# A change to a kernel

A Trainium2 kernel in raw Bass. Each change is traced through the code before it is run; then its result is given, and at the end why.

## The inputs

From the reference program:

~~~python
D_MODEL = 1024
BATCH = 1
SEQ = 256
DEPTH = 2
D_MIX = D_MODEL
ML_WIDTH = D_MIX // 2
ML_HEADS = 4
ML_HEAD_DIM = ML_WIDTH // ML_HEADS
RG_WIDTH = D_MIX - ML_WIDTH
RG_BLOCKS = 8
RG_BLOCK_DIM = RG_WIDTH // RG_BLOCKS
RG_C = 8.0
CONV_WIDTH = 4
CHUNK = 128
D_IN = 4 * ML_WIDTH + 2 * ML_HEADS + 2 * RG_WIDTH
D_FF_DENSE = ((8 * D_MODEL // 3 + 127) // 128) * 128
N_EXPERTS = 8
TOP_K = 2
D_FF_EXPERT = 7 * D_MODEL // 2
N_DENSE = (DEPTH + 1) // 2
N_MOE = DEPTH // 2
EPS = 1e-6
kernel_name = 'hybrid_mlstm_rglru_moe'
_drawn_inputs = setup_inputs
def setup_inputs(seed: int = 0) -> dict:
    key = jax.random.key(seed)
    ks = jax.random.split(key, 32)
    def nrm(k, shape, scale):
        return scale * jax.random.normal(k, shape, jnp.float32)
    def gain(k, shape):
        return 1.0 + 0.02 * jax.random.normal(k, shape, jnp.float32)
    f_bias = jnp.linspace(3.0, 6.0, ML_HEADS, dtype=jnp.float32)
    ml_b_if = jnp.concatenate([nrm(ks[3], (DEPTH, ML_HEADS), 0.1),
                               f_bias + nrm(ks[4], (DEPTH, ML_HEADS), 0.1)], axis=-1)
    u = jax.random.uniform(ks[10], (DEPTH, RG_WIDTH), jnp.float32, 0.9, 0.999)
    a0 = u ** (1.0 / RG_C)
    rg_lam = jnp.log(a0) - jnp.log1p(-a0)
    return {
        'x': nrm(ks[0], (BATCH, SEQ, D_MODEL), 1.0),
        'norm_mix_g': gain(ks[1], (DEPTH, D_MODEL)),
        'w_in': nrm(ks[2], (DEPTH, D_MODEL, D_IN), D_MODEL ** -0.5),
        'ml_b_if': ml_b_if,
        'ml_norm_g': gain(ks[5], (DEPTH, ML_WIDTH)),
        'rg_conv_w': nrm(ks[6], (DEPTH, CONV_WIDTH, RG_WIDTH), CONV_WIDTH ** -0.5),
        'rg_conv_b': nrm(ks[7], (DEPTH, RG_WIDTH), 0.01),
        'rg_w_a': nrm(ks[8], (DEPTH, RG_BLOCKS, RG_BLOCK_DIM, RG_BLOCK_DIM), RG_BLOCK_DIM ** -0.5),
        'rg_b_a': nrm(ks[9], (DEPTH, RG_WIDTH), 0.01),
        'rg_w_x': nrm(ks[11], (DEPTH, RG_BLOCKS, RG_BLOCK_DIM, RG_BLOCK_DIM), RG_BLOCK_DIM ** -0.5),
        'rg_b_x': nrm(ks[12], (DEPTH, RG_WIDTH), 0.01),
        'rg_lam': rg_lam,
        'rg_norm_g': gain(ks[13], (DEPTH, RG_WIDTH)),
        'w_out': nrm(ks[14], (DEPTH, D_MIX, D_MODEL), D_MIX ** -0.5),
        'norm_ffn_g': gain(ks[15], (DEPTH, D_MODEL)),
        'ffn_w_gate': nrm(ks[16], (N_DENSE, D_MODEL, D_FF_DENSE), D_MODEL ** -0.5),
        'ffn_w_up': nrm(ks[17], (N_DENSE, D_MODEL, D_FF_DENSE), D_MODEL ** -0.5),
        'ffn_w_down': nrm(ks[18], (N_DENSE, D_FF_DENSE, D_MODEL), D_FF_DENSE ** -0.5),
        'moe_w_router': nrm(ks[19], (N_MOE, D_MODEL, N_EXPERTS), D_MODEL ** -0.5),
        'moe_w_gate': nrm(ks[20], (N_MOE, N_EXPERTS, D_MODEL, D_FF_EXPERT), D_MODEL ** -0.5),
        'moe_w_up': nrm(ks[21], (N_MOE, N_EXPERTS, D_MODEL, D_FF_EXPERT), D_MODEL ** -0.5),
        'moe_w_down': nrm(ks[22], (N_MOE, N_EXPERTS, D_FF_EXPERT, D_MODEL), D_FF_EXPERT ** -0.5),
        'norm_final_g': gain(ks[23], (D_MODEL,)),
    }
def setup_inputs(seed=0):
    import zlib
    import numpy as np
    out = dict(_drawn_inputs(seed))
    spreads = {}
    factors = {'ml_norm_g': 2.922, 'rg_b_a': 21.59, 'rg_b_x': 10.694, 'norm_final_g': 8.479}
    for name, (base, spread) in spreads.items():
        noise = np.random.default_rng([zlib.crc32(name.encode()), seed]).standard_normal(out[name].shape)
        drawn = base * np.exp(spread * noise) if base else spread * noise
        out[name] = jnp.asarray(drawn.astype(out[name].dtype))
    for name, factor in factors.items():
        out[name] = (out[name] * factor).astype(out[name].dtype)
    return out
~~~

## The kernel

This version passes the check below. Parts that the changes do not touch are left out, as marked.

~~~python
from contextlib import ExitStack
import numpy as np
import concourse.bass as bass
from concourse import mybir
F32 = mybir.dt.float32
F32R = mybir.dt.float32r
I32 = mybir.dt.int32
U32 = mybir.dt.uint32
ALU = mybir.AluOpType
ACT = mybir.ActivationFunctionType
AX = mybir.AxisListType
P = 128
BANK = 512
RAW = 6
SPLIT = 3
UNIT = 2048
# ... lines 17 to 26 left out
def hybrid_kernel(nc, x, norm_mix_g, w_in, ml_b_if, ml_norm_g, rg_conv_w, rg_conv_b, rg_w_a, rg_b_a,
                  rg_w_x, rg_b_x, rg_lam, rg_norm_g, w_out, norm_ffn_g, ffn_w_gate, ffn_w_up,
                  ffn_w_down, moe_w_router, moe_w_gate, moe_w_up, moe_w_down, norm_final_g, out):
    _, S, D = x.shape
    LAYERS = w_in.shape[0]
    ML = ml_norm_g.shape[1]
    RG = rg_lam.shape[1]
# ... lines 34 to 39 left out
    TT = S // P
    KD = D // P
    KR = RG // P
    GB = rg_w_a.shape[2]
    CONV_PAD = TAPS - 1
    assert (LAYERS, TT, KD, KR, H, DH, E) == (2, 2, 8, 4, 4, P, 8)
    COLS = UNIT // KD
    MIX_UNITS = (4 * ML + 2 * RG) // COLS
    OUT_UNITS = D * D // (P * UNIT)
    FFN_STEPS = FD // COLS
    MIX0 = 0
    FFN0 = MIX0 + MIX_UNITS + OUT_UNITS
    MIX1 = FFN0 + 3 * FFN_STEPS
    MOE0 = MIX1 + MIX_UNITS + OUT_UNITS
    FB = FE // BANK
    ITEM_UNITS = 6 * FB
    OVER = E
    assert MIX_UNITS == 12 and OUT_UNITS == 4 and FFN_STEPS % 2 == 1 and ITEM_UNITS % RAW == 0
    with ExitStack() as ctx:
        def sb(name, shape, dt=F32):
            return ctx.enter_context(nc.sbuf_tensor(name, shape, dt))
# ... lines 61 to 76 stand in the diff
        small_lo = sb("small_lo", [P, SMALL + P], F32R)
        small_raw = sb("small_raw", [P, SMALL + P])
        smallT = sb("smallT", [E, S])
        ident = sb("ident", [P, P])
        tri = sb("tri", [P, P])
        ones = sb("ones", [P, P])
        last = sb("last", [P, P])
        acausal = sb("acausal", [P, P])
        iota = sb("iota", [P, P])
        block_a = sb("block_a", [P, KR, P])
        block_x = sb("block_x", [P, KR, P])
        gain_row = sb("gain_row", [P, D])
        if_bias = sb("if_bias", [P, LAYERS, 2 * H])
        arena = [sb(f"arena{i}", [P, 1024]) for i in range(10)]
        x_pad = sb("x_pad", [P, KR, S + CONV_PAD])
        PROWS = LAYERS * (2 * KD + (TAPS + 5) * KR)
        pcol = sb("pcol", [P, PROWS])
        sml = sb("sml", [P, 512])
        qT, kT, v_tok, sig_o, w_dec, decT, num_s, kwc, r_g, i_g = arena
        c4 = lambda t: t[:, :].rearrange("p (c h s) -> p c h s", c=TT, h=H)
        hv = lambda t: t.rearrange("p (h s) -> p h s", h=H)
        rv = lambda t: t[:, :].rearrange("p (k s) -> p k s", k=KR)
        hv4 = lambda bank: bank.rearrange("p (h s) -> p h s", h=H)
        num_s_half = lambda c: num_s[:, c * BANK:(c + 1) * BANK]
        kw_tok = kwc[:, 0:BANK].rearrange("p (h s) -> p h s", h=H)
        c_st = kwc[:, BANK:2 * BANK].rearrange("p (h s) -> p h s", h=H)
        xc = xn[:, 0, :].rearrange("p (k s) -> p k s", k=KR)
        gate_g = xn[:, 1, :].rearrange("p (k s) -> p k s", k=KR)
        silu_s = qT[:, :].rearrange("p (b n) -> p b n", b=2)
        hid = kT[:, :].rearrange("p (b n) -> p b n", b=2)
# ... lines 107 to 113 left out
        ssq, std, rstd = cols(TT), cols(TT), cols(TT)
# ... lines 115 to 155 left out
        ps = ctx.enter_context(nc.psum_tensor("ps", [P, 8, BANK], F32))
        SM = 2
        loaded = [sem(f"unit_loaded{i}") for i in range(RAW)]
        hi_done, lo_done = sem("unit_hi_done"), sem("unit_lo_done")
        used = sem("unit_used")
# ... lines 161 to 166 left out
        resid_ready, std_ready, xn_ready = sem("resid_ready"), sem("std_ready"), sem("xn_ready")
        xT_ps, u_hi_s, u_lo_s = sem("xT_in_psum"), sem("u_hi_s"), sem("u_lo_s")
        proj_out = sem("projection_evacuated")
        small_ps, smallT_s = sem("small_ps"), sem("smallT_s")
        acc_half = sem("acc_first_tile")
# ... lines 172 to 182 left out
        a_s, a2_s, sqrt_in, sqrt_out = sem("decay_s"), sem("decay_sq_s"), sem("sqrt_in"), sem("sqrt_out")
        ix_s, y_s = sem("gated_input_s"), sem("y_rg_raw_s")
# ... lines 185 to 198 left out
        def mix_cols(l, j):
            starts = [4 * ML + 2 * H, 0, ML, 2 * ML, 4 * ML + 2 * H + RG, 3 * ML]
            if j < MIX_UNITS:
                c = starts[j // 2] + COLS * (j % 2)
# ... lines 203 to 208 stand in the diff
                for w, t in ((rg_w_a, block_a), (rg_w_x, block_x)):
                    eng.dma_start(t[GB * h:GB * h + GB, :, GB * h:GB * h + GB],
# ... lines 211 to 213 left out
        def _(sp):
            def load(n, src, k, extra=0):
                if n >= RAW:
                    sp.wait_ge(lo_done, extra + (n - RAW + 1))
                sp.dma_start(unit3(raw[n % RAW], k), src).then_inc(loaded[n % RAW], 16)
            def mixer(l, base, first=0):
                for j in range(first, MIX_UNITS + OUT_UNITS):
                    load(base + j, mix_cols(l, j), KD if j < MIX_UNITS else 2)
            sp.dma_start(resid[:, :, :], x_v).then_inc(x_loaded, 16)
            mixer(0, MIX0)
            gate_v, up_v, down_v = deep(ffn_w_gate[0]), deep(ffn_w_up[0]), deep(ffn_w_down[0])
            load(FFN0, gate_v[:, :, 0:COLS], KD)
            load(FFN0 + 1, up_v[:, :, 0:COLS], KD)
            with sp.Fori(0, FFN_STEPS // 2) as it:
                for a in range(2):
                    n, i = FFN0 + 2 + 3 * a, it * 2 + (1 + a)
                    load(n, gate_v[:, :, bass.ds(i * COLS, COLS)], KD, it * 6)
                    load(n + 1, up_v[:, :, bass.ds(i * COLS, COLS)], KD, it * 6)
                    load(n + 2, down_v[:, bass.ds(it * 4 + 2 * a, 2), :], 2, it * 6)
            load(MIX1 - 1, down_v[:, 2 * FFN_STEPS - 2:2 * FFN_STEPS, :], 2)
            sp.wait_ge(gx_ps, 1)
            load_blocks(sp, 1)
            mixer(1, MIX1)
            sp.wait_ge(yml_s, LAYERS)
            sp.dma_start(gain_row[:, :], norm_final_g.partition_broadcast(P)).then_inc(final_loaded, 16)
            half = KD // 2
# ... lines 240 to 268 left out
            for t in range(TT):
                sp.dma_start(out_v[:, t, :], xn[:, t, :]).then_inc(out_s, 16)
            sp.wait_ge(out_s, 16 * TT)
        @block.gpsimd
        def _(pool):
# ... lines 274 to 292 left out
            for l in range(LAYERS):
                pool.wait_ge(conv_s, l + 1)
                pool.wait_ge(gx_read, l + 1)
                g.tensor_tensor(rv(i_g), rv(i_g), xc, ALU.mult).then_inc(ix_s, 1)
                pool.wait_ge(a_s, l + 1)
                g.tensor_tensor(kT[:, :], r_g[:, :], r_g[:, :], ALU.mult).then_inc(a2_s, 1)
                pool.wait_ge(y_s, l + 1)
                g.tensor_tensor(r_g[:, :], i_g[:, :], i_g[:, :], ALU.mult).then_inc(ysq_s, 1)
        @block.scalar
        def _(act):
# ... lines 303 to 311 stand in the diff
                        if t == 0:
                            act.wait_ge(x_loaded, 16)
                            act.wait_ge(consts_s, 1)
                    else:
                        act.wait_ge(resid_ready, 2 * m - 1 + t)
                    std_tile(t)
            def std_tile(t):
                act_own.after(act, a.activation(xn[:, t, :], resid[:, t, :], ACT.Square, accum_out=ssq[:, t:t + 1]))
                a.activation(std[:, t:t + 1], ssq[:, t:t + 1], ACT.Sqrt, bias=eps_c, scale=1.0 / D).then_inc(std_ready, 1)
            def norm_hi(m, l, which):
                act.wait_ge(pcol_s, 1)
                for b in range(4):
                    act.wait_ge(xT_ps, 4 * m + b + 1)
                    for k in (2 * b, 2 * b + 1):
                        ins = a.activation(u_hi[:, k, :], ps[:, 4 + b, (k % 2) * S:(k % 2) * S + S], ACT.Copy,
                                           scale=pc(l, which, k))
                    ins.then_inc(u_hi_s, 1)
            def mixer(l, base):
                if l == 0:
                    norm_std(0)
                    hi(base)
                    act.wait_ge(small_loaded, 16 * (3 + 2 * LAYERS))
                    act.wait_ge(small_zero, 1)
# ... lines 335 to 346 stand in the diff
                    tiles = bank.rearrange("p (k s) -> p k s", k=2)
                    by_tok = lambda t: t[:, :].rearrange("p (c n) -> p c n", c=TT)[:, :, second * COLS:(second + 1) * COLS]
                    if part == 0:
                        ins = a.copy(x_pad[:, 2 * second:2 * second + 2, CONV_PAD:], tiles)
                    elif part in (1, 2):
                        ins = a.copy((qT, kT)[part - 1][:, second * BANK:(second + 1) * BANK], bank)
                    elif part == 3:
                        ins = a.copy(by_tok(v_tok), tiles)
# ... lines 355 to 359 left out
                def recurrent_gate(out_t, bias):
                    for k in range(KR):
# ... lines 362 to 394 stand in the diff
                for c in range(TT):
                    act.wait_ge(dt_ps, 2 * l + c + 1)
                    ins = a.copy(decT[:, c * BANK:(c + 1) * BANK], ps[:, 4 + c, :])
                ins.then_inc(decT_s, 1)
                act.wait_ge(c_ps, l + 1)
                a.copy(c_st, ps[:, 3, :].rearrange("p (h s) -> p h s", h=H))
# ... lines 401 to 421 stand in the diff
            at = 0
# ... lines 423 to 426 left out
            sm = lambda i: small_raw[:, i * KD * E:(i + 1) * KD * E].rearrange("p (k n) -> p k n", k=KD)
# ... lines 428 to 435 left out
            mixer(0, MIX0)
            hi(FFN0)
            hi(FFN0 + 1)
            norm_std(1)
            norm_hi(1, 0, "ffn")
            def ffn_step(n, par, i, extra, turns, has_down):
                if has_down:
                    hi(n + 2, extra, turns)
                act.wait_ge(used, extra + n + 1)
# ... lines 445 to 448 left out
                hi(nxt, extra, turns)
                act.wait_ge(hid_s, i + 1)
                if has_down:
                    act.wait_ge(used, extra + n)
                a.copy(hid_hi[:, par, :], hid[:, par, :]).then_inc(hT_hi, 1)
# ... lines 454 to 475 left out
            with act.Fori(0, n_over + E) as j:
                ju, jt = j * ITEM_UNITS, j * (ITEM_UNITS // RAW)
                def silu(n, k, extra=0):
                    act.wait_ge(used, ju + extra + (n + 1))
                    act.wait_ge(mhid, j * FB + k)
                    a.activation(silu_s[:, 0, :], ps[:, 0, :], ACT.Silu).then_inc(msilu, 1)
                def hT(k):
                    act.wait_ge(mhT_ps, j * FB + k + 1)
                    a.copy(hid_hi[:, 0, :], ps[:, 2, :]).then_inc(mhT_hi, 1)
# ... lines 485 to 497 left out
                a.copy(slotT[:, :, :], ps[:, 7, 0:TT * P].rearrange("p (t s) -> p t s", t=TT)).then_inc(sT_s, 1)
# ... lines 499 to 514 left out
                for b in range(2):
                    act.wait_ge(used, ju + (MOE0 + ITEM_UNITS))
                    a.copy(y_hi[:, b * BANK:(b + 1) * BANK], ps[:, 3 + b, :]).then_inc(yh_s, 1)
# ... lines 518 to 521 left out
        def _(dve):
            v = nc.vector
            own = lambda ins: dve_own.after(dve, ins)
# ... lines 525 to 537 stand in the diff
                        ins = v.scalar_tensor_tensor(u_lo[:, k, :], ps[:, 4 + b, (k % 2) * S:(k % 2) * S + S],
                                                     pc(l, which, k), u_hi[:, k, :].bitcast(F32), ALU.mult, ALU.subtract)
                    ins.then_inc(u_lo_s, 1)
            def log1p(z, s_, s2, p):
                own(v.tensor_scalar(s_, z, 2.0, None, ALU.add))
                own(v.reciprocal(s_, s_))
# ... lines 544 to 546 left out
                for n in (13, 11, 9, 7, 5, 3):
                    own(v.scalar_tensor_tensor(p, p, 1.0 / n, s2, ALU.add, ALU.mult))
                own(v.scalar_tensor_tensor(p, p, 1.0, s_, ALU.add, ALU.mult))
# ... lines 550 to 555 stand in the diff
                    ins = v.tensor_tensor(r, ps[:, bank + 2 * t + h, :], r, ALU.add)
                ins.then_inc(resid_ready, 1)
# ... lines 558 to 574 stand in the diff
                                    bc(if_bias[:, l, :], 1, [P, TT, 2 * H]), ALU.add))
                ig, fg = z_if[:, :, 0:H], z_if[:, :, H:2 * H]
# ... lines 577 to 594 stand in the diff
                v.tensor_tensor(decT[:, :].rearrange("p (n s) -> p n s", s=P), bc(ident[:, :], 1, [P, TT * H, P]),
                                bc(r_in, 2, [P, TT * H, P]), ALU.mult).then_inc(diag_s, 1)
                dve.wait_ge(proj_out, l * MIX_UNITS + 2)
                for j in range(TAPS):
                    for k in range(KR):
                        row = x_pad[:, k, j:j + S]
                        tap = pc(l, "conv", j * KR + k)
                        if j == 0:
                            ins = v.tensor_scalar(xc[:, k, :], row, tap, pc(l, "conv_b", k), ALU.mult, ALU.add)
                        else:
                            ins = v.scalar_tensor_tensor(xc[:, k, :], row, tap, xc[:, k, :], ALU.mult, ALU.add)
# ... lines 606 to 612 stand in the diff
                own(ins)
                own(v.tensor_reduce(cmax, w_dec[:, :].rearrange("p (n s) -> p n s", s=P), AX.X, ALU.max))
# ... lines 615 to 621 stand in the diff
                own(v.tensor_tensor(m_run[:, H:2 * H], cmax[:, H:2 * H], m_prev, ALU.max))
                v.tensor_tensor(exp_in[:, 0:H], r_in[:, 0:H], sel_out[:, 0:H], ALU.subtract)
                v.tensor_tensor(exp_in[:, H:2 * H], m_prev, m_run[:, H:2 * H], ALU.subtract)
                v.scalar_tensor_tensor(exp_in[:, 2 * H:4 * H], b_cum, -1.0, m_run, ALU.mult,
# ... lines 626 to 632 stand in the diff
                    w = w_dec[:, c * BANK:(c + 1) * BANK]
                    ins = v.scalar_tensor_tensor(w, ps[:, 6 + c, :], float(DH) ** -0.5, w, ALU.mult, ALU.mult)
                ins.then_inc(dec_s, 1)
                dve.wait_ge(kt_ps, l + 1)
# ... lines 637 to 649 stand in the diff
                own(v.tensor_tensor(hv(num_s_half(1)), hv4(ps[:, 4, :]), bc(isc, 2, [P, H, P]), ALU.mult))
                v.tensor_tensor(num_s_half(1), ps[:, 7, :], num_s_half(1), ALU.add)
                own(v.tensor_tensor(den[:, H:2 * H], den[:, H:2 * H], qn, ALU.add))
                own(v.scalar_tensor_tensor(den, den, -1.0, den, ALU.mult, ALU.max))
                own(v.tensor_tensor(den, den, exp_out[:, 2 * H:4 * H], ALU.max))
                own(v.reciprocal(den, den))
                v.tensor_tensor(hv(num_s_half(0)), hv4(ps[:, 6, :]), bc(den[:, 0:H], 2, [P, H, P]), ALU.mult)
# ... lines 657 to 688 stand in the diff
                                    u_hi[:, 2 * b:2 * b + 2, :].bitcast(F32), ALU.subtract).then_inc(yT_lo, 1)
                lo(base + 16)
                dve.wait_ge(used, base + 14)
                for t in range(TT):
                    for h in range(2):
                        r = resid[:, t, h * BANK:(h + 1) * BANK]
# ... lines 695 to 710 stand in the diff
                dve.wait_ge(used, extra + (n + 2))
# ... lines 712 to 714 left out
                lo(nxt, extra)
                dve.wait_ge(hT_hi, i + 1)
                v.tensor_tensor(hid_lo[:, par, :], hid[:, par, :], hid_hi[:, par, :].bitcast(F32),
                                ALU.subtract).then_inc(hT_lo, 1)
                lo(nxt + 1, extra)
            ffn_step(FFN0, 0, 0, 0, False)
# ... lines 721 to 733 stand in the diff
            def slots(q):
# ... lines 735 to 752 left out
            v.tensor_tensor(chosen, hot1, hot2, ALU.add).then_inc(chosen_s, 1)
# ... lines 754 to 756 left out
            own(v.tensor_scalar(slot_of[:, :, 0:E], topf, -1.0, None, ALU.add))
            slots(slice(0, 1))
            v.tensor_scalar(slot_of[:, :, E:2 * E], topf, -1.0 - P, None, ALU.add)
            v.memset(tabf, 0.0)
            own(v.tensor_scalar(ov, ps[:, SM, 32:32 + E], float(P), None, ALU.is_gt))
            own(v.tensor_tensor_scan(ovc, ov, zero8, 0.0, ALU.add, ALU.add))
# ... lines 763 to 792 left out
            def scatter_add(j, q):
                for n, b in enumerate(SCATTER):
# ... lines 795 to 797 left out
                    v.scalar_tensor_tensor(r, ps[:, b, :], gate2[:, t, q], r, ALU.mult, ALU.add).then_inc(sc_add, 1)
            gather_lo(0)
            with dve.Fori(0, n_over + E) as j:
# ... lines 801 to 803 left out
                def mult(n, k, extra=0):
                    dve.wait_ge(used, ju + extra + (n + 1))
                    dve.wait_ge(msilu, j * FB + (k + 1))
                    v.tensor_tensor(hid[:, 0, :], silu_s[:, 0, :], ps[:, 1, :], ALU.mult).then_inc(mhid, 1)
                def hT(k):
                    dve.wait_ge(mhT_hi, j * FB + (k + 1))
                    v.tensor_tensor(hid_lo[:, 0, :], ps[:, 2, :], hid_hi[:, 0, :].bitcast(F32), ALU.subtract).then_inc(mhT_lo, 1)
# ... lines 811 to 841 left out
                for b in range(2):
                    dve.wait_ge(yh_s, j * 2 + (b + 1))
                    v.tensor_tensor(y_lo[:, b * BANK:(b + 1) * BANK], ps[:, 3 + b, :],
                                    y_hi[:, b * BANK:(b + 1) * BANK].bitcast(F32), ALU.subtract).then_inc(yl_s, 1)
# ... lines 846 to 848 left out
            for t in range(TT):
                dve.wait_ge(std_ready, 9 + t)
                own(v.reciprocal(rstd[:, t:t + 1], std[:, t:t + 1]))
                v.scalar_tensor_tensor(xn[:, t, :], resid[:, t, :], rstd[:, t:t + 1], gain_row[:, :],
                                       ALU.mult, ALU.mult).then_inc(fin_s, 1)
        @block.tensor
        def _(pe):
# ... lines 856 to 862 left out
                return ins
# ... lines 864 to 870 stand in the diff
            def norm_T(m):
# ... lines 872 to 883 stand in the diff
                ins.then_inc(small_ps, 1)
            def small_back(i, signal):
                pe.wait_ge(smallT_s, i)
# ... lines 887 to 897 stand in the diff
            def by_token(n, bank):
                ready(n)
                w = split(n, KD)
                for t in range(TT):
                    for k in range(KD):
                        ins = triple(ps[:, bank, t * COLS:(t + 1) * COLS], lambda a: u_[a][:, k, t * P:(t + 1) * P],
                                     lambda a: w(a)[:, k, :], k == 0, k == KD - 1)
                ins.then_inc(used, 1)
            def rows_product(n, x_of, bank, first, final, tiles=TT, half=False):
                w = split(n, 2)
                for t in range(tiles):
                    for r in range(2):
                        for h in range(2):
                            ins = triple(ps[:, bank + 2 * t + h, :], lambda a: x_of(a, r, t),
                                         lambda a: w(a)[:, r, h * BANK:(h + 1) * BANK],
                                         first and r == 0, final and r == 1)
                    if half and t == 0:
                        ins.then_inc(acc_half, 1)
# ... lines 916 to 925 stand in the diff
                    (by_token if j // 2 in (3, 5) else by_column)(base + j, j % 2)
# ... lines 927 to 934 left out
                for c in range(TT):
                    ins = T.matmul(ps[:, 4 + c, :], ones[:, :], decT[:, c * BANK:(c + 1) * BANK], start=True, stop=True)
# ... lines 937 to 941 left out
                pe.wait_ge(proj_out, l * MIX_UNITS + 6)
                head = lambda t, h, c: t[:, h * S + c * P:h * S + (c + 1) * P]
                col = lambda b, h: ps[:, b, h * P:(h + 1) * P]
                for c in range(TT):
                    for h in range(H):
                        ins = T.matmul(col(6 + c, h), head(qT, h, c), head(kT, h, c), start=True, stop=True)
                ins.then_inc(qk_ps, 1)
                for h in range(H):
                    ins = T.transpose(col(3, h), head(kT, h, 0), ident[:, :])
# ... lines 951 to 955 left out
                for k in range(KR):
# ... lines 957 to 971 left out
                pe.wait_ge(proj_out, l * MIX_UNITS + 8)
# ... lines 973 to 994 left out
                for t in range(TT):
                    for k in range(KR):
                        ins = T.matmul(ps[:, SM, 48 + t:49 + t], rv(r_g)[:, k, t * P:(t + 1) * P], ones[:, 0:1],
                                       start=k == 0, stop=k == KR - 1)
# ... lines 999 to 1001 left out
                pe.wait_ge(proj_out, (l + 1) * MIX_UNITS)
                def out_unit(j, bank):
                    ready(base + j)
                    row = ((j - MIX_UNITS) * 2 + ML // P) % KD
                    rows_product(base + j, lambda a, r, t: u_[a][:, row + r, t * P:(t + 1) * P], bank, j % 2 == 0, j % 2 == 1,
                                 half=j == MIX_UNITS + OUT_UNITS - 1)
# ... lines 1008 to 1021 left out
            T.transpose(ps[:, 4, 0:PROWS], prow[0:PROWS, :], ident[0:PROWS, 0:PROWS]).then_inc(rows_T, 1)
# ... lines 1023 to 1029 stand in the diff
                rows_product(n, lambda a, r, t: hid_[a][:, par, r * S + t * P:r * S + (t + 1) * P], 4, first, final,
                             half=final)
            def ffn_step(n, par, i, first, extra=0):
                pe.wait_ge(silu_done, i - 1)
                by_column(n, par, extra)
# ... lines 1035 to 1041 stand in the diff
            with pe.Fori(1, FFN_STEPS // 2) as it:
                for b in range(2):
                    ffn_step(FFN0 + 2 + 3 * b, 1 - b, it * 2 + (1 + b), False, it * 6)
# ... lines 1045 to 1052 stand in the diff
            T.matmul(ps[:, SM, 16 + E:16 + 2 * E], ones[:, :], chosen[:, 0, :], start=True, stop=False)
            T.matmul(ps[:, SM, 16 + E:16 + 2 * E], tri[:, :], chosen[:, 1, :], start=False, stop=True)
            T.matmul(ps[:, SM, 32:32 + E], ones[:, :], chosen[:, 0, :], start=True, stop=False)
            T.matmul(ps[:, SM, 32:32 + E], ones[:, :], chosen[:, 1, :], start=False, stop=True).then_inc(pos_ps, 1)
            def gather(count):
                pe.wait_ge(slots_s, count + 1)
                for b in range(2):
                    for k in range(4 * b, 4 * b + 4):
                        for t in range(TT):
                            ins = T.matmul(ps[:, 5 + b, (k % 4) * P:(k % 4) * P + P], xn[:, t, k * P:(k + 1) * P],
                                           slot1h[:, t, :], start=t == 0, stop=t == TT - 1)
                    ins.then_inc(gat_ps, 1)
            def scatter():
                for n, b in enumerate((5, 6, 7, 2)):
                    t, h = n // 2, n % 2
                    T.matmul(ps[:, b, :], slotT[:, t, :], y_hi[:, h * BANK:(h + 1) * BANK], start=True, stop=False)
                    T.matmul(ps[:, b, :], slotT[:, t, :], y_lo[:, h * BANK:(h + 1) * BANK], start=False,
# ... lines 1070 to 1074 left out
            with pe.Fori(0, n_over + E) as j:
                ju = j * ITEM_UNITS
                half = KD // 2
                def half_depth(n, bank, a, extra):
                    ready(n, ju + extra)
                    w = split(n, half)
                    for k in range(half):
                        ins = triple(ps[:, bank, :], lambda x_: u_[x_][:, half * a + k, 0:P], lambda x_: w(x_)[:, k, :],
                                     a == 0 and k == 0, a == 1 and k == half - 1)
                    ins.then_inc(used, 1)
# ... lines 1085 to 1148 left out
~~~

## The check

Each version is built for the chip and then run in the instruction-level simulator with its race detector on. The run must end, and the outputs must be finite and agree with the reference within bounds. A version can fail by a data race, a semaphore race, a deadlock, NaN or inf, wrong values, a read of memory that it has not written, or a refusal by the build. The simulator fills memory that was never written with NaN and refuses most reads of bytes that still belong to an earlier tile.

## Change 1, to the kernel above

~~~diff
--- before.py
+++ after.py
@@ -61,16 +61,15 @@
         def sem(name):
             return ctx.enter_context(nc.semaphore(name))
         raw = [sb(f"raw{i}", [P, UNIT]) for i in range(RAW)]
-        w_hi = [sb(f"w_hi{i}", [P, UNIT], F32R) for i in range(SPLIT)]
-        w_lo = [sb(f"w_lo{i}", [P, UNIT], F32R) for i in range(SPLIT)]
+        w_hi = [sb(f"w_hi{i}", [P, UNIT], F32R) for i in range(SPLIT + 1)]
+        w_lo = [sb(f"w_lo{i}", [P, UNIT], F32R) for i in range(SPLIT + 1)]
         resid = sb("resid", [P, TT, D])
         xn = sb("xn", [P, TT, D])
         u_hi = sb("u_hi", [P, KD, S], F32R)
         u_lo = sb("u_lo", [P, KD, S], F32R)
-        hid_hi = sb("hid_hi", [P, 2, BANK], F32R)
-        hid_lo = sb("hid_lo", [P, 2, BANK], F32R)
-        y_hi = sb("y_hi", [P, D], F32R)
-        y_lo = sb("y_lo", [P, D], F32R)
+        hid_hi = w_hi[SPLIT][:, 0:2 * BANK].rearrange("p (b n) -> p b n", b=2)
+        hid_lo = w_hi[SPLIT][:, 2 * BANK:].rearrange("p (b n) -> p b n", b=2)
+        y_hi, y_lo = w_lo[SPLIT][:, 0:D], w_lo[SPLIT][:, D:2 * D]
         slotT = sb("slotT", [P, TT, P], F32R)
         SMALL = 3 * KD * E
         small_hi = sb("small_hi", [P, SMALL + P], F32R)
@@ -203,6 +202,16 @@
                 return deep(w_in[l])[:, :, c:c + COLS]
             r = ((j - MIX_UNITS) * 2 + ML // P) % KD
             return deep(w_out[l])[:, r:r + 2, :]
+        def pair(n):
+            for base in (MIX0, MIX1):
+                if 0 <= n - base < MIX_UNITS + OUT_UNITS:
+                    return (1, 2, 0, SPLIT)[(n - base) % (SPLIT + 1)]
+            return n % SPLIT
+        def pair_free(n):
+            for base in (MIX0, MIX1):
+                if SPLIT <= n - base < MIX_UNITS + OUT_UNITS:
+                    return n - SPLIT
+            return n - SPLIT + 1
         unit3 = lambda t, k: t[:, :].rearrange("p (k n) -> p k n", k=k)
         def load_blocks(eng, l):
             for h in range(2):
@@ -303,9 +312,9 @@
             a = nc.scalar
             def hi(n, extra=0, turns=0):
                 act.wait_ge(loaded[n % RAW], turns * 16 + 16 * (n // RAW + 1))
-                if n >= SPLIT:
-                    act.wait_ge(used, extra + (n - SPLIT + 1))
-                a.copy(w_hi[n % SPLIT][:, :], raw[n % RAW][:, :]).then_inc(hi_done, 1)
+                if pair_free(n) > 0:
+                    act.wait_ge(used, extra + pair_free(n))
+                a.copy(w_hi[pair(n)][:, :], raw[n % RAW][:, :]).then_inc(hi_done, 1)
             def norm_std(m):
                 for t in range(TT):
                     if m == 0:
@@ -335,12 +344,12 @@
                     a.copy(small_hi[:, :], small_raw[:, :]).then_inc(small_hi_s, 1)
                     norm_hi(0, 0, "mix")
                     hi(base + 1)
-                    hi(base + 2)
                 else:
                     hi(base + 1)
-                    hi(base + 2)
                     norm_std(2 * l)
                     norm_hi(2 * l, l, "mix")
+                hi(base + 2)
+                hi(base + 3)
                 def evac(j):
                     act.wait_ge(used, base + j + 1)
                     bank, part, second = ps[:, j % 2, :], j // 2, j % 2
@@ -362,33 +371,33 @@
                         ins = a.activation(rv(out_t)[:, k, :], ps[:, 4 + k // 2, (k % 2) * S:(k % 2) * S + S], ACT.Sigmoid,
                                            bias=pc(l, bias, k))
                     return ins
-                hi(base + 3)
                 evac(0)
+                hi(base + 4)
                 act.wait_ge(nabs_s, l + 1)
                 a.activation(e_f, nabs, ACT.Exp).then_inc(ef_s, 1)
                 act.wait_ge(lamn_s, l + 1)
                 a.activation(lam_e, lam_n, ACT.Exp).then_inc(lame_s, 1)
                 for j in range(1, 5):
-                    hi(base + j + 3)
                     evac(j)
+                    hi(base + j + 4)
                 act.wait_ge(expin_s, l + 1)
                 a.activation(exp_out, exp_in, ACT.Exp).then_inc(expout_s, 1)
                 act.wait_ge(wm_s, l + 1)
                 a.activation(w_dec[:, :], w_dec[:, :], ACT.Exp).then_inc(wexp_s, 1)
-                hi(base + 8)
                 evac(5)
+                hi(base + 9)
                 act.wait_ge(ga_ps, l + 1)
                 recurrent_gate(r_g, "b_a").then_inc(ga_read, 1)
-                hi(base + 9)
                 evac(6)
+                hi(base + 10)
                 act.wait_ge(gx_ps, l + 1)
                 recurrent_gate(i_g, "b_x").then_inc(gx_read, 1)
                 act.wait_ge(conv_s, l + 1)
                 for k in range(KR):
                     ins = a.activation(x_pad[:, k, CONV_PAD:], rv(r_g)[:, k, :], ACT.Tanh, scale=decay[:, k:k + 1])
                 act_own.after(act, ins)
-                hi(base + 10)
                 evac(7)
+                hi(base + 11)
                 for k in range(KR):
                     ins = a.activation(rv(r_g)[:, k, :], rv(r_g)[:, k, :], ACT.Exp, scale=lam_c[:, k:k + 1])
                 ins.then_inc(a_s, 1)
@@ -401,21 +410,20 @@
                 a.copy(n_st, ps[:, SM, 32:32 + H]).then_inc(c_s, 1)
                 act.wait_ge(sqrt_in, l + 1)
                 a.activation(kT[:, :], kT[:, :], ACT.Sqrt).then_inc(sqrt_out, 1)
-                hi(base + 11)
                 evac(8)
                 hi(base + 12)
                 evac(9)
+                hi(base + 13)
                 act.wait_ge(hsq_s, l + 1)
                 a.activation(hstd, hsq, ACT.Sqrt, bias=eps_c, scale=1.0 / DH).then_inc(hstd_s, 1)
-                hi(base + 13)
                 evac(10)
                 hi(base + 14)
                 evac(11)
+                hi(base + 15)
                 act.wait_ge(yrg_s, l + 1)
                 a.copy(u_hi[:, 4:8, :], rv(kT)).then_inc(yr_hi, 1)
                 act.wait_ge(ssq_ps, l + 1)
                 a.activation(std_rg, ps[:, SM, 48:48 + TT], ACT.Sqrt, bias=eps_c, scale=1.0 / RG).then_inc(rgstd_s, 1)
-                hi(base + 15)
                 for b in range(2):
                     act.wait_ge(yT_ps, 2 * l + b + 1)
                     a.copy(u_hi[:, 2 * b:2 * b + 2, :], ps[:, 4 + b, :].rearrange("p (k s) -> p k s", k=2)).then_inc(yT_hi, 1)
@@ -525,13 +533,13 @@
             bc = lambda ap, axis, shape: ap.unsqueeze(axis).broadcast_to(shape)
             def lo(n, extra=0):
                 dve.wait_ge(hi_done, extra + (n + 1))
-                v.tensor_tensor(w_lo[n % SPLIT][:, :], raw[n % RAW][:, :], w_hi[n % SPLIT][:, :].bitcast(F32),
+                v.tensor_tensor(w_lo[pair(n)][:, :], raw[n % RAW][:, :], w_hi[pair(n)][:, :].bitcast(F32),
                                 ALU.subtract).then_inc(lo_done, 1)
-            def norm(m, l, which):
-                for t in range(TT):
-                    dve.wait_ge(std_ready, 2 * m + t + 1)
-                    own(v.reciprocal(rstd[:, t:t + 1], std[:, t:t + 1]))
-                    v.tensor_scalar(xn[:, t, :], resid[:, t, :], rstd[:, t:t + 1], None, ALU.mult).then_inc(xn_ready, 1)
+            def norm_tile(m, t):
+                dve.wait_ge(std_ready, 2 * m + t + 1)
+                own(v.reciprocal(rstd[:, t:t + 1], std[:, t:t + 1]))
+                v.tensor_scalar(xn[:, t, :], resid[:, t, :], rstd[:, t:t + 1], None, ALU.mult).then_inc(xn_ready, 1)
+            def norm_lo(m, l, which):
                 for b in range(4):
                     dve.wait_ge(u_hi_s, 4 * m + b + 1)
                     for k in (2 * b, 2 * b + 1):
@@ -550,6 +558,15 @@
             def transpose_small(i):
                 dve.wait_ge(small_ps, i)
                 v.tensor_copy(smallT[:, :], ps[0:E, 3, 0:S]).then_inc(smallT_s, 1)
+            def add_and_norm(m, last_unit):
+                dve.wait_ge(acc_half, m)
+                add_tile(0, 4)
+                dve.wait_ge(resid_ready, 2 * m - 1)
+                norm_tile(m, 0)
+                dve.wait_ge(used, last_unit + 1)
+                add_tile(1, 4)
+                dve.wait_ge(resid_ready, 2 * m)
+                norm_tile(m, 1)
             def add_tile(t, bank):
                 for h in range(2):
                     r = resid[:, t, h * BANK:(h + 1) * BANK]
@@ -558,17 +575,17 @@
             def mixer(l, base):
                 if l == 0:
                     lo(base)
-                    norm(0, 0, "mix")
+                    for t in range(TT):
+                        norm_tile(0, t)
+                    norm_lo(0, 0, "mix")
                     dve.wait_ge(small_hi_s, 1)
                     v.tensor_tensor(small_lo[:, :], small_raw[:, :], small_hi[:, :].bitcast(F32),
                                     ALU.subtract).then_inc(small_lo_s, 1)
                     lo(base + 1)
-                    lo(base + 2)
                 else:
-                    lo(base + 1)
-                    lo(base + 2)
-                    norm(2 * l, l, "mix")
+                    norm_lo(2 * l, l, "mix")
                 transpose_small(l + 1)
+                lo(base + 2)
                 lo(base + 3)
                 dve.wait_ge(gates_ps, l + 1)
                 own(v.tensor_tensor(z_if, ps[:, SM, 0:TT * 2 * H].rearrange("p (c n) -> p c n", c=TT),
@@ -577,18 +594,19 @@
                 c2 = lambda t: t.rearrange("p (c h) -> p c h", c=TT)
                 v.scalar_tensor_tensor(c2(nabs), fg, -1.0, fg, ALU.mult, ALU.min).then_inc(nabs_s, 1)
                 v.scalar_tensor_tensor(lam_n, pcs(l, "lam"), -1.0, pcs(l, "lam"), ALU.mult, ALU.min).then_inc(lamn_s, 1)
+                lo(base + 4)
                 dve.wait_ge(ef_s, l + 1)
                 log1p(e_f, ls_a, ls_b, ls_c)
                 own(v.tensor_scalar(c2(ls_a), fg, 0.0, None, ALU.min))
                 v.scalar_tensor_tensor(log_f, ls_c, -2.0, ls_a, ALU.mult, ALU.add).then_inc(logf_s, 1)
-                lo(base + 4)
+                lo(base + 5)
                 dve.wait_ge(lame_s, l + 1)
                 log1p(lam_e, lam_a, lam_b, decay)
                 own(v.tensor_scalar(lam_a, pcs(l, "lam"), -1.0, 0.0, ALU.mult, ALU.max))
                 own(v.scalar_tensor_tensor(lam_b, decay, 2.0, lam_a, ALU.mult, ALU.add))
                 v.tensor_scalar(decay, lam_b, 8.0, None, ALU.mult)
                 v.tensor_scalar(lam_c, lam_b, -8.0, None, ALU.mult)
-                lo(base + 5)
+                lo(base + 6)
                 dve.wait_ge(cum_ps, l + 1)
                 own(v.tensor_copy(b_cum, ps[:, SM, 16:16 + TT * H]))
                 own(v.tensor_tensor(c2(r_in), ig, c2(b_cum), ALU.subtract))
@@ -606,7 +624,7 @@
                     if j < TAPS - 1:
                         own(ins)
                 ins.then_inc(conv_s, 1)
-                lo(base + 6)
+                lo(base + 7)
                 dve.wait_ge(r_ps, l + 1)
                 for c in range(TT):
                     ins = v.tensor_tensor(c4(w_dec)[:, c], hv4(ps[:, 4 + c, :]), bc(acausal[:, :], 1, [P, H, P]), ALU.add)
@@ -615,7 +633,7 @@
                 own(v.tensor_scalar(m_run[:, 0:H], cmax[:, 0:H], 0.0, None, ALU.max))
                 v.tensor_copy(sel_in[:, 0:H], m_run[:, 0:H])
                 v.tensor_copy(sel_in[:, H:2 * H], b_cum[:, 0:H]).then_inc(sel_s, 1)
-                lo(base + 7)
+                lo(base + 8)
                 dve.wait_ge(sel_ps, l + 1)
                 own(v.tensor_copy(sel_out, ps[:, SM, 24:24 + 2 * H]))
                 own(v.tensor_tensor(m_prev, sel_out[:, 0:H], sel_out[:, H:2 * H], ALU.add))
@@ -626,7 +644,7 @@
                                        ALU.subtract).then_inc(expin_s, 1)
                 v.tensor_tensor(w_dec[:, :].rearrange("p (n s) -> p n s", s=P), w_dec[:, :].rearrange("p (n s) -> p n s", s=P),
                                 bc(m_run, 2, [P, TT * H, P]), ALU.subtract).then_inc(wm_s, 1)
-                lo(base + 8)
+                lo(base + 9)
                 dve.wait_ge(wexp_s, l + 1)
                 dve.wait_ge(qk_ps, l + 1)
                 for c in range(TT):
@@ -637,13 +655,19 @@
                 dve.wait_ge(expout_s, l + 1)
                 own(v.tensor_scalar(exp_out[:, 0:H], exp_out[:, 0:H], float(DH) ** -0.5, None, ALU.mult))
                 v.tensor_tensor(kw_tok, hv4(ps[:, 3, :]), bc(exp_out[:, 0:H], 2, [P, H, P]), ALU.mult).then_inc(kw_s, 1)
-                lo(base + 9)
+                lo(base + 10)
                 dve.wait_ge(dec_s, l + 1)
                 own(v.tensor_reduce(den, w_dec[:, :].rearrange("p (n s) -> p n s", s=P), AX.X, ALU.add))
-                lo(base + 10)
+                lo(base + 11)
                 dve.wait_ge(a2_s, l + 1)
                 v.scalar_tensor_tensor(rv(kT), rv(kT), 1.0, x_pad[:, :, CONV_PAD:], ALU.add, ALU.mult).then_inc(sqrt_in, 1)
-                lo(base + 11)
+                lo(base + 12)
+                dve.wait_ge(sqrt_out, l + 1)
+                dve.wait_ge(ix_s, l + 1)
+                own(v.tensor_tensor(i_g[:, :], i_g[:, :], kT[:, :], ALU.mult))
+                for k in range(KR):
+                    ins = v.tensor_tensor_scan(rv(kT)[:, k, :], rv(r_g)[:, k, :], rv(i_g)[:, k, :], 0.0, ALU.mult, ALU.add)
+                own(ins)
                 dve.wait_ge(inter_ps, l + 1)
                 isc = exp_out[:, H:2 * H]
                 v.tensor_tensor(qn, ps[:, SM, 36:36 + H], isc, ALU.mult)
@@ -657,32 +681,25 @@
                 own(v.tensor_tensor(hv(num_s_half(1)), hv(num_s_half(1)), bc(den[:, H:2 * H], 2, [P, H, P]), ALU.mult))
                 own(v.tensor_tensor(decT[:, :], num_s[:, :], num_s[:, :], ALU.mult))
                 v.tensor_reduce(hsq, decT[:, :].rearrange("p (n s) -> p n s", s=P), AX.X, ALU.add).then_inc(hsq_s, 1)
-                lo(base + 12)
-                dve.wait_ge(sqrt_out, l + 1)
-                dve.wait_ge(ix_s, l + 1)
-                own(v.tensor_tensor(i_g[:, :], i_g[:, :], kT[:, :], ALU.mult))
-                for k in range(KR):
-                    ins = v.tensor_tensor_scan(rv(kT)[:, k, :], rv(r_g)[:, k, :], rv(i_g)[:, k, :], 0.0, ALU.mult, ALU.add)
-                own(ins)
+                lo(base + 13)
                 dve.wait_ge(proj_out, l * MIX_UNITS + 10)
                 v.tensor_tensor(rv(i_g), rv(kT), gate_g, ALU.mult).then_inc(y_s, 1)
                 dve.wait_ge(y_s, l + 1)
                 v.tensor_tensor(rv(kT), rv(i_g), bc(pcs(l, "rgn"), 2, [P, KR, S]), ALU.mult).then_inc(yrg_s, 1)
-                lo(base + 13)
+                lo(base + 14)
                 dve.wait_ge(hstd_s, l + 1)
                 own(v.reciprocal(hrstd, hstd))
                 own(v.tensor_tensor(num_s[:, :].rearrange("p (n s) -> p n s", s=P), num_s[:, :].rearrange("p (n s) -> p n s", s=P),
                                     bc(hrstd, 2, [P, TT * H, P]), ALU.mult))
                 nv = num_s[:, :].rearrange("p (c n) -> p c n", c=TT)
                 own(v.tensor_tensor(nv, nv, bc(gain_row[:, l * ML:(l + 1) * ML], 1, [P, TT, ML]), ALU.mult))
-                lo(base + 14)
+                lo(base + 15)
                 dve.wait_ge(yr_hi, l + 1)
                 v.tensor_tensor(u_lo[:, 4:8, :], rv(kT), u_hi[:, 4:8, :].bitcast(F32), ALU.subtract).then_inc(yr_lo, 1)
                 dve.wait_ge(proj_out, (l + 1) * MIX_UNITS)
                 v.tensor_tensor(num_s[:, :], num_s[:, :], sig_o[:, :], ALU.mult).then_inc(yml_s, 1)
                 dve.wait_ge(rgstd_s, l + 1)
                 own(v.reciprocal(rstd_rg, std_rg))
-                lo(base + 15)
                 for b in range(2):
                     dve.wait_ge(yT_hi, 2 * l + b + 1)
                     v.tensor_tensor(u_lo[:, 2 * b:2 * b + 2, :], ps[:, 4 + b, :].rearrange("p (k s) -> p k s", k=2),
@@ -695,16 +712,12 @@
                         ins = v.scalar_tensor_tensor(r, ps[:, 2 * t + h, :], rstd_rg[:, t:t + 1], r, ALU.mult, ALU.add)
                 own(ins)
                 lo(base + 17)
-                dve.wait_ge(acc_half, 2 * l + 1)
-                add_tile(0, 4)
-                dve.wait_ge(used, base + 16)
-                add_tile(1, 4)
-                dve.wait_ge(resid_ready, 4 * l + 2)
+                add_and_norm(2 * l + 1, base + 15)
             dve.wait_ge(rows_T, 1)
             v.tensor_copy(pcol[:, :], ps[:, 4, 0:PROWS]).then_inc(pcol_s, 1)
             dve.wait_ge(pcol_s, 1)
             mixer(0, MIX0)
-            norm(1, 0, "ffn")
+            norm_lo(1, 0, "ffn")
             def ffn_step(n, par, i, extra, has_down):
                 if has_down:
                     lo(n + 2, extra)
@@ -721,13 +734,10 @@
             with dve.Fori(0, FFN_STEPS // 2) as it:
                 for b in range(2):
                     ffn_step(FFN0 + 2 + 3 * b, (1 + b) % 2, it * 2 + (1 + b), it * 6, True)
-            dve.wait_ge(acc_half, 2)
-            add_tile(0, 4)
-            dve.wait_ge(used, MIX1)
-            add_tile(1, 4)
-            dve.wait_ge(resid_ready, 4)
+            lo(MIX1 + 1)
+            add_and_norm(2, MIX1 - 1)
             mixer(1, MIX1)
-            norm(3, 1, "ffn")
+            norm_lo(3, 1, "ffn")
             v.memset(y_hi[:, :].bitcast(F32), 0.0)
             v.memset(y_lo[:, :].bitcast(F32), 0.0)
             v.memset(slotT[:, :, :].bitcast(F32), 0.0).then_inc(moe_zero, 1)
@@ -864,7 +874,7 @@
             u_ = (u_hi, u_lo)
             hid_ = (hid_hi, hid_lo)
             def split(n, k):
-                w = unit3(w_hi[n % SPLIT], k), unit3(w_lo[n % SPLIT], k)
+                w = unit3(w_hi[pair(n)], k), unit3(w_lo[pair(n)], k)
                 return lambda a: w[a]
             def ready(n, extra=0):
                 pe.wait_ge(lo_done, extra + (n + 1))
@@ -872,12 +882,16 @@
                 for t in range(TT):
                     pe.wait_ge(xn_ready, 2 * m + t + 1)
                     for k in range(KD):
+                        if m > 0 and t == 0 and k == KD // 2:
+                            pe.wait_ge(resid_ready, 2 * m)
                         c = (k % 2) * S + t * P
                         ins = T.transpose(ps[:, 4 + k // 2, c:c + P], xn[:, t, k * P:(k + 1) * P], ident[:, :])
                         if t == TT - 1 and k % 2:
                             ins.then_inc(xT_ps, 1)
-            def small_product(which):
+            def small_product(which, m):
                 for k in range(KD):
+                    if k % 2 == 0:
+                        pe.wait_ge(u_lo_s, 4 * m + k // 2 + 1)
                     c = (which * KD + k) * E
                     ins = triple(ps[:, 3, 0:S], lambda a: u_[a][:, k, :],
                                  lambda a: (small_hi, small_lo)[a][:, c:c + P], k == 0, k == KD - 1, False)
@@ -887,11 +901,13 @@
                 for t in range(TT):
                     ins = T.transpose(ps[:, SM, t * E:(t + 1) * E], smallT[:, t * P:(t + 1) * P], ident[0:E, 0:E])
                 ins.then_inc(signal, 1)
-            def by_column(n, bank, extra=0):
+            def by_column(n, bank, extra=0, norm=None):
                 ready(n, extra)
                 w = split(n, KD)
                 for c in range(2):
                     for k in range(KD):
+                        if norm is not None and c == 0 and k % 2 == 0:
+                            pe.wait_ge(u_lo_s, 4 * norm + k // 2 + 1)
                         ins = triple(ps[:, bank, c * S:(c + 1) * S], lambda a: u_[a][:, k, :],
                                      lambda a: w(a)[:, k, c * P:(c + 1) * P], k == 0, k == KD - 1, False)
                 ins.then_inc(used, 1)
@@ -916,10 +932,9 @@
                 ins.then_inc(used, 1)
             def mixer(l, base):
                 norm_T(2 * l)
-                pe.wait_ge(u_lo_s, 8 * l + 4)
                 if l == 0:
                     pe.wait_ge(small_lo_s, 1)
-                small_product(l)
+                small_product(l, 2 * l)
                 def unit(j):
                     if j >= 2:
                         pe.wait_ge(proj_out, l * MIX_UNITS + j - 1)
@@ -1023,7 +1038,6 @@
             pe.wait_ge(pcol_s, 1)
             mixer(0, MIX0)
             norm_T(1)
-            pe.wait_ge(u_lo_s, 8)
             def down(n, par, i, first=False, final=False, extra=0):
                 ready(n, extra)
                 pe.wait_ge(hT_lo, i + 1)
@@ -1035,7 +1049,7 @@
                 pe.wait_ge(hid_s, i - 1)
                 by_column(n + 1, 2 + par, extra)
                 down(n + 2, 1 - par, i - 1, first=first, extra=extra)
-            by_column(FFN0, 0)
+            by_column(FFN0, 0, norm=1)
             by_column(FFN0 + 1, 2)
             ffn_step(FFN0 + 2, 1, 1, True)
             ffn_step(FFN0 + 5, 0, 2, False)
@@ -1045,8 +1059,7 @@
             down(MIX1 - 1, 0, FFN_STEPS - 1, final=True)
             mixer(1, MIX1)
             norm_T(3)
-            pe.wait_ge(u_lo_s, 16)
-            small_product(2)
+            small_product(2, 3)
             small_back(LAYERS + 1, logit_ps)
             pe.wait_ge(chosen_s, 1)
             T.matmul(ps[:, SM, 16:16 + E], tri[:, :], chosen[:, 0, :], start=True, stop=True)
~~~

### Trace

1. Hunks in order.
 - Buffers: `w_hi`, `w_lo` grow to four; `hid_hi`, `hid_lo` become halves of `w_hi[3]`, and `y_hi`, `y_lo` halves of `w_lo[3]`.
 - `pair`, `pair_free` are new; `hi`, `lo`, `split` use them.
 - Scalar mixer: most `hi` calls move after an `evac`, one unit further ahead.
 - Vector: `norm` splits into `norm_tile` and `norm_lo`; `add_and_norm` is new; most `lo` calls move one unit ahead; the scan moves before the numerator work; `lo(MIX1 + 1)` moves before the FFN's residual add.
 - Tensor: `norm_T` waits on `resid_ready` at k=4; whole `u_lo_s` waits become per-block waits.

2. Constants. D_FF_DENSE is 2816, so FFN_STEPS = 11, FFN0 = 16, MIX1 = 49, MOE0 = 65, ITEM_UNITS = 42. Space: two added tiles of 8 KiB per partition replace four of 4 KiB, so growth is zero.

3. Does a slot get overwritten while its unit is still read?
 - Mixer 0 takes slots 1,2,0,3 repeating. Unit 4 (slot 1) waits `used`>=1, so unit 0 is done. Unit 15 (slot 3) waits `used`>=12, so unit 11 is done. Units 0 to 3 need no wait and get none.
 - Leaving: units 12,13,14,15 hold 1,2,0,3. Unit 16 is 16%3=1, waits 14, needs unit 12. Unit 17 is slot 2, waits 15, needs 13. Unit 18 is slot 0, waits 16, needs 14.
 - Entering mixer 1: units 46,47,48 hold 1,2,0. Unit 49 (slot 1) waits 47, 50 (slot 2) waits 48, 51 (slot 0) waits 49. Each is exactly the predecessor's count.
 - MoE: unit 65 (slot 2) waits 63 and needs 62; 66 (slot 0) waits 64 and needs 63; 67 (slot 1) waits 65 and needs 61. Loop trips add 6 or 42, both multiples of 3, so the static slot stays valid.
 `lo` follows `hi_done`, so `w_lo` inherits the wait.

4. Does the aliasing collide? Unit 15 owns slot 3 until `used`=16. The first `hid_hi` copy follows `act.wait_ge(used, extra + n + 1)` = 17; `hid_lo` follows `dve.wait_ge(used, extra + (n + 2))` = 18. Unit 52 (j=3) writes `w_hi[3]` after `pair_free(52)` = 49, and the last down product, unit 48, is the 49th increment, so the hidden operands have been read. Vector's own reads of `hid_hi` precede `hT_lo`, which that product waited for.
 `v.memset(y_hi...)` comes after `add_and_norm(3, 64)`, which waits `used`>=65, so unit 64 has finished with `w_lo[3]`. MoE hidden writes come later, after `used`>=66. The views are slices with ordinary `[:, par, :]` indexing and `.bitcast(F32)`, as `u_hi[:, k, :]` already has. These close.

5. Does `add_and_norm` count properly? For m=1: `acc_half`>=1, `add_tile(0,4)` raises `resid_ready` to 1, the wait is 1. Scalar's `std_tile(0)` waits 2m-1+0 = 1, then raises `std_ready` to 3; `norm_tile(1,0)` waits 3. `used`>=16, second tile, `resid_ready` 2, `std_ready` 4. For m=2 the values are 3,4 and 5,6, with `acc_half` 2 from `half=final`. For m=3: 5,6 and 7,8. Scalar writes `xn` as Square scratch before `std_ready`, and Vector overwrites after it. The same-engine read of `resid` is behind a semaphore wait; the Trainium skill's Vector page says the drain alone does not make such a read safe.

6. Does `norm_T` collide with the residual add in PSUM? Tile 0 of the sum is banks 4,5; tile 1 is 6,7. Transposes k=0..3 of t=0 write banks 4,5 after `xn_ready` 2m+1, which Vector gives after waiting `resid_ready` 2m-1. Vector may then be reading banks 6,7. At k=4 Tensor waits `resid_ready` 2m before bank 6. The PSUM page of the Trainium skill forbids two engines on one bank and quadrant; this arrangement keeps them on different banks. The m=0 case has no prior readers.

7. Do the per-block `u_lo_s` waits cover the reads? Block b covers k=2b,2b+1; `small_product` waits 4m+k//2+1 before them, reaching 4m+4 at k=6. `by_column(FFN0, 0, norm=1)` waits 5..8 in its c=0 pass; c=1 and FFN0+1 follow. Mixer units follow `small_product`. `u_lo` comes after `u_hi`, so both operands are covered. Output banks 3 and 0 differ from banks 4..7 still being converted. Bank 3's old reader, the Vector work before `norm_lo`, is ordered through the first wait.

8. Does the new look-ahead deadlock? An old `lo(n)` needed `used`>=n-2; its replacement `lo(n+1)` needs `used`>=(n+1)-3, the same count, and the `evac(n-3)` now in front needs that count too. By position:
 - `lo(4)`: after `evac(0)`, `used`>=1; Vector has already signalled `nabs_s`, `lamn_s`.
 - `lo(6)` before `cum_ps`: `evac(2)`, `used`>=3, and the old `lo(5)` also needed 3.
 - `lo(8)` before `sel_ps`: `evac(4)`, `used`>=5. Scalar waits for `expin_s` only after `hi(8)`.
 - `lo(9)`: after `wm_s`, signalled just before.
 - `lo(11)`: after `gx_ps` and `conv_s`, as the old `lo(10)`.
 - `lo(12)`: Scalar needs `dt_ps`, `c_ps`, `sqrt_in`, whose Vector inputs `dec_s`, `kw_s`, `sqrt_in` come earlier.
 - `lo(13)`: `evac(9)` precedes Scalar's `hsq_s` wait. `lo(14)` follows `hsq_s`; `lo(15)` follows `evac(11)`, before Scalar's `yrg_s` wait.
 The exact placement of Tensor's units is in left-out lines, but the counts needed do not rise.

9. `lo(50)` before the FFN add: `hi(50)` waits `used`>=48, which Tensor reaches without Vector's add; `norm_std(2)` follows `hi(50)` on Scalar. `hi(51)`, `hi(52)` come after `norm_hi(2)`, and Vector asks for them after `transpose_small(2)`, which needs only the norm. Loads need `lo_done`>=n-5, at most 47 for unit 52. No cycle.

10. Moved scan: it reads `kT`, `r_g`, `i_g` after `sqrt_out` and `ix_s`; the numerator work touches `num_s`, `den`, `qn`, `decT`. `inter_ps` needs `c_s`, which Scalar gives before the square root. Pool overwrites `r_g` only after `y_s`. Nothing is shared.

11. Nothing found leads to a failure. The riskiest new access is unit 52's write over the hidden operands in `w_hi[3]`, closed by `act.wait_ge(used, extra + pair_free(n))` at 49; next is the early transposing, closed by `pe.wait_ge(resid_ready, 2 * m)`. The remaining doubt is in left-out lines. The forecast is a pass.

Verdict before the run: it passes the check (chance of passing: 88 in 100).

### Result

The version passed the check.

## Why change 1 passed

A near version failed with a data race:

~~~text
PsumBankConflict: PSUM bank conflict (core 0): PE WRITE(ps) and the earlier DVE READ(ps) both use PSUM bank 6, partitions 0-31, and nothing orders them: the earlier instruction is DVE instruction #138 and engine PE is only synchronized with DVE instructions through #137.
Prior Instruction I-1393 : DVE TensorTensor wait:S[unit_used]>=16 out=[dt.float32@resid_set+1024:[[2048, 128], [1, 512]]] in=[dt.float32@ps_set+3072:[[4096, 128], [1, 512]], dt.float32@resid_set+1024:[[2048, 128], [1, 512]]] op=AluOpType.add 
[cut]
~~~

From that version to this one:

~~~diff
--- before.py
+++ after.py
@@ -595,4 +595,5 @@
                 v.scalar_tensor_tensor(c2(nabs), fg, -1.0, fg, ALU.mult, ALU.min).then_inc(nabs_s, 1)
                 v.scalar_tensor_tensor(lam_n, pcs(l, "lam"), -1.0, pcs(l, "lam"), ALU.mult, ALU.min).then_inc(lamn_s, 1)
+                lo(base + 4)
                 dve.wait_ge(ef_s, l + 1)
                 log1p(e_f, ls_a, ls_b, ls_c)
@@ -882,4 +883,6 @@
                     pe.wait_ge(xn_ready, 2 * m + t + 1)
                     for k in range(KD):
+                        if m > 0 and t == 0 and k == KD // 2:
+                            pe.wait_ge(resid_ready, 2 * m)
                         c = (k % 2) * S + t * P
                         ins = T.transpose(ps[:, 4 + k // 2, c:c + P], xn[:, t, k * P:(k + 1) * P], ident[:, :])
~~~

The riskiest place is the early transposing in `norm_T`. After `norm_tile(m, 0)` raises `xn_ready` to 2m + 1, Tensor writes `ps[:, 4 + k // 2, ...]` while Vector may still be adding tile 1. `add_tile(1, 4)` reads `ps[:, bank + 2 * t + h, :]`, which is banks 6 and 7. Transposes k = 0 to 3 stay in banks 4 and 5, already read by tile 0; k = 4 enters bank 6.

The line that keeps this right is `pe.wait_ge(resid_ready, 2 * m)` at t = 0, k = `KD // 2`. Each `add_tile` raises `resid_ready` once, on its second add, so 2, 4 and 6 for m = 1, 2, 3 mean that tile 1 has left PSUM.

The near version lacked that wait. It also lacked the `lo(base + 4)` that the first hunk adds; that call stands before these adds in Vector's order, so it cannot hold Tensor behind them, and the message does not concern it. The message names a DVE add waiting for `unit_used` >= 16, with output at `resid_set+1024` and input at `ps_set+3072`. Since 3072 / 512 = 6, that is tile 1, h = 0, for m = 1. PE was ordered only through instruction #137, likely the `norm_tile` write that raises `xn_ready`. The PE write is not printed; likely it is the k = 4 transpose.

The rule comes from the message and from the Trainium skill's PSUM page: two engines must not use one bank and quadrant at once. That page reports a hardware error and wrong data; on a chip this was not run.

The trace in hindsight. The forecast was right. Step 6 decided it: tile 1 in banks 6 and 7, transposes k = 0 to 3 in banks 4 and 5, and the wait at k = 4. One sentence of step 6 is false: the m=0 case does have a prior reader, since Vector's `v.tensor_copy(pcol[:, :], ps[:, 4, 0:PROWS])` reads bank 4 first; `pe.wait_ge(pcol_s, 1)` before `mixer(0, MIX0)` orders it, so the forecast is not harmed. Recounted: `pair_free` gives 47, 48, 49 for units 49, 50, 51, and 49 for unit 52; `resid_ready` reaches 2, 4, 6; space growth is zero. Step 8 rested partly on left-out Tensor lines, step 10 on the left-out wait behind `inter_ps`, and step 4 on unprinted MoE lines for its count of 66. The pass settles those doubts for the simulator only.

To carry over. When a normalisation is split so that one tile's transposes start while another tile's sum is still being read from PSUM, map each transpose index to its bank, and check for a wait on the last reader before the first write to each bank.
